# A change to a kernel

A Trainium2 kernel in Tile. Each change is traced through the code before it is run; then its result is given, and at the end why.

## The inputs

From the reference program:

~~~python
D_MODEL = 1024
BATCH = 1
SEQ = 512
DEPTH = 2
GRID_W = 64
CTX_LEN = 256
HEAD_DIM = 64
NA_HEADS = 8
NA_WIDTH = NA_HEADS * HEAD_DIM
WIN_R = 8
WIN_C = 16
GQA_Q_HEADS = 8
GQA_KV_HEADS = 2
GQA_GROUP = GQA_Q_HEADS // GQA_KV_HEADS
GQA_WIDTH = GQA_Q_HEADS * HEAD_DIM
GQA_KV_WIDTH = GQA_KV_HEADS * HEAD_DIM
Q_BLOCK = 128
ROPE_THETA = 10000.0
ROT_AXIS = HEAD_DIM // 2
EPS = 1e-6
SPLIT_SIZES = (NA_WIDTH, NA_WIDTH, GQA_KV_WIDTH, GQA_KV_WIDTH,
               NA_WIDTH, GQA_WIDTH, NA_WIDTH, GQA_WIDTH, D_MODEL, D_MODEL)
KV_COLS = 2 * NA_WIDTH + 2 * GQA_KV_WIDTH
IN_COLS = sum(SPLIT_SIZES)
kernel_name = "hybrid_na_gqa_prefix_dit"
_drawn_inputs = setup_inputs
def setup_inputs(seed: int = 0) -> dict:
    key = jax.random.key(seed)
    ks = jax.random.split(key, 16)
    f32 = jnp.float32
    nrm = lambda k, shape, s: jax.random.normal(k, shape, f32) * s
    return {
        "x": nrm(ks[0], (BATCH, SEQ, D_MODEL), 1.0),
        "c": nrm(ks[1], (BATCH, D_MODEL), 1.0),
        "ctx": nrm(ks[2], (BATCH, CTX_LEN, D_MODEL), 1.0),
        "c_ctx": nrm(ks[3], (D_MODEL,), 1.0),
        "w_ada": nrm(ks[4], (DEPTH, D_MODEL, 3 * D_MODEL), D_MODEL ** -0.5),
        "b_ada": nrm(ks[5], (DEPTH, 3 * D_MODEL), 0.02),
        "norm_g": 1.0 + nrm(ks[6], (DEPTH, D_MODEL), 0.05),
        "w_in": nrm(ks[7], (DEPTH, D_MODEL, IN_COLS), D_MODEL ** -0.5),
        "q_norm_a": 1.0 + nrm(ks[8], (DEPTH, HEAD_DIM), 0.05),
        "k_norm_a": 1.0 + nrm(ks[9], (DEPTH, HEAD_DIM), 0.05),
        "q_norm_b": 1.0 + nrm(ks[10], (DEPTH, HEAD_DIM), 0.05),
        "k_norm_b": 1.0 + nrm(ks[11], (DEPTH, HEAD_DIM), 0.05),
        "rpb": nrm(ks[12], (DEPTH, NA_HEADS, 2 * WIN_R - 1, 2 * WIN_C - 1), 0.1),
        "w_o_a": nrm(ks[13], (DEPTH, NA_WIDTH, D_MODEL), NA_WIDTH ** -0.5),
        "w_o_b": nrm(ks[14], (DEPTH, GQA_WIDTH, D_MODEL), GQA_WIDTH ** -0.5),
        "w_out": nrm(ks[15], (DEPTH, D_MODEL, D_MODEL), D_MODEL ** -0.5),
    }
def setup_inputs(seed=0):
    import zlib
    import numpy as np
    out = dict(_drawn_inputs(seed))
    spreads = {}
    factors = {'b_ada': 3.645,
     'norm_g': 3.98,
     'q_norm_a': 8.0,
     'k_norm_a': 8.0,
     'q_norm_b': 8.0,
     'k_norm_b': 8.0,
     'rpb': 8.0}
    for name, (base, spread) in spreads.items():
        noise = np.random.default_rng([zlib.crc32(name.encode()), seed]).standard_normal(out[name].shape)
        drawn = base * np.exp(spread * noise) if base else spread * noise
        out[name] = __import__('jax').numpy.asarray(drawn.astype(out[name].dtype))
    for name, factor in factors.items():
        out[name] = (out[name] * factor).astype(out[name].dtype)
    return out
~~~

## The kernel

This version passes the check below. Parts that the changes do not touch are left out, as marked.

~~~python
from contextlib import ExitStack
import concourse.bass as bass
import concourse.tile as tile
from concourse import mybir
from concourse._compat import with_exitstack
F32 = mybir.dt.float32
F32R = mybir.dt.float32r
BF16 = mybir.dt.bfloat16
AF = mybir.ActivationFunctionType
ALU = mybir.AluOpType
AX = mybir.AxisListType.X
DM = 1024
NLAT = 512
NCTX = 256
NTOK = NLAT + NCTX
HD = 64
GRID_W = 64
ROWS = 8
# ... lines 19 to 30 stand in the diff
XB, RX = 6, 2
C_AK, C_AV, C_BKV, C_AQ, C_BQ, C_AZ, C_BZ, C_GA, C_GB = (
    0, 512, 1024, 1280, 1792, 2304, 2816, 3328, 4352)
def R(ap):
    return ap.bitcast(F32R)
def F(ap):
    return ap.bitcast(F32)
@with_exitstack
def hybrid_kernel(es: ExitStack, tc, x, ctx, cvec, w_ada, w_ada0, small, gvec, w_in, w_o_a, w_o_b, w_out,
                  bias_int, bias_edge, rope, ident_d, out):
    nc = tc.nc
    V, S, G, T = nc.vector, nc.scalar, nc.gpsimd, nc.tensor
    cp = es.enter_context(tc.tile_pool(name="cp", bufs=1))
    bigp = es.enter_context(tc.tile_pool(name="bigp", bufs=9))
    wp = es.enter_context(tc.tile_pool(name="wp", bufs=8))
    sp = es.enter_context(tc.tile_pool(name="sp", bufs=3))
    ztp = es.enter_context(tc.tile_pool(name="ztp", bufs=2))
    drp = es.enter_context(tc.tile_pool(name="drp", bufs=1, space=bass.MemoryType.DRAM))
    uid = [0]
    def nm(s):
        uid[0] += 1
        return f"{s}_{uid[0]}"
    def big(name):
        return bigp.tile([128, 3072], F32, tag="big", name=nm(name))
    pm = {}
    def ps_pool(stack, kind, bufs, cols):
        pool = tc.tile_pool(name=nm("ps" + kind), bufs=bufs, space=bass.MemoryType.PSUM, reuse_waits="tile")
        pm[kind] = (stack.enter_context(pool), cols)
    ps_pool(es, "f", 1, 512)
    ps_pool(es, "t", 2, 512)
    es.callback(lambda: pm["es"].close())
    def open_ps(x=0, **kinds):
        if "es" in pm:
            pm["es"].close()
        pm["es"] = ExitStack()
        pm["n"], pm["i"] = x + 1, 0
        if x:
            kinds["x"] = (x, 512)
        for kind, (bufs, cols) in kinds.items():
            ps_pool(pm["es"], kind, bufs, cols)
    def psw(n=512, kind="w"):
        if kind == "w":
            kind = "f" if pm["i"] % pm["n"] == 0 else "x"
            pm["i"] += 1
        pool, cols = pm[kind]
        return pool.tile([128, cols], F32, tag=kind, name=nm("ps" + kind))[:, :n]
# ... lines 77 to 88 left out
    open_ps(x=5)
# ... lines 90 to 101 left out
    def load_x(t):
        xt = npool.tile([128, DM], F32, tag="x", name=nm("x"), bufs=XB)
        nc.sync.dma_start(xt, x_src(t))
        xts0.append(xt)
# ... lines 106 to 108 left out
    G.memset(ehalf, -0.5)
    cth = stp.tile([16, 128], F32, name="cth")
    S.activation(cth, crow, AF.Tanh, scale=0.5)
    csl = stp.tile([16, 128], F32, name="csl")
    V.scalar_tensor_tensor(csl, cth, 1.0, crow, ALU.add, ALU.mult)
# ... lines 114 to 118 left out
    pt = psw(16, "t")
    T.transpose(pt, csl, ident[0:16, 0:16])
    V.tensor_copy(scol[:, :, 0:2], pt.rearrange("p (v k) -> p k v", v=2))
    gcol = cp.tile([128, 68], F32, name="gcol")
    pt = psw(68, "t")
    T.transpose(pt, stg, ident[0:68, 0:68])
    V.tensor_copy(gcol, pt)
    bsc = cp.tile([128, 2, 8], F32, name="bsc")
    V.tensor_scalar(bsc, gcol[:, 0:32].rearrange("p (l a k) -> p l a k", l=2, a=2)[:, :, 1, :], 1.0, None, ALU.add)
# ... lines 128 to 131 left out
        return wp.tile([128, 512], F32, tag="raw", name=nm("raw"), bufs=3)
    def mod_finish(l, sums, k0, k1):
# ... lines 134 to 136 left out
        V.tensor_tensor(sh, sums[:, 0].rearrange("p k v -> p v k"), row(gcol[:, 16 * l + k0:16 * l + k1]), ALU.add)
        V.tensor_tensor(sc, sums[:, 1].rearrange("p k v -> p v k"), row(bsc[:, l, k0:k1]), ALU.add)
        V.tensor_tensor(sc, sc, row(g32[:, l, k0:k1]), ALU.mult)
    def ada_load(q, pool):
        ws = []
        for h in range(2):
# ... lines 143 to 145 left out
            ws.append(w)
        return ws
    def ada_part(q, ws, pool):
        pt = psw(512, "t")
        for h, w in enumerate(ws):
            for j in range(4):
                T.matmul(pt[32 * j:32 * j + 32], scol[:, 4 * h + j, :], w[:, j, :], start=h == 0, stop=h == 1)
        row = pool.tile([128, 512], F32, tag="row", name=nm("row"), bufs=1)
        S.copy(row, pt)
        pt = psw(512, "t")
        for f in range(4):
            T.transpose(pt[:, 128 * f:128 * f + 128], row[:, 128 * f:128 * f + 128], ident)
        sums = pool.tile([128, 2, 2, 2], F32, tag="sums", name=nm("sums"))
        V.tensor_reduce(sums.rearrange("p a f v -> p (a f) v"),
                        pt.rearrange("p (f j v) -> p f v j", f=4, j=4)[:, :, 0:2, :], AX, ALU.add)
        mod_finish(0, sums, 2 * q, 2 * q + 2)
    def ada_steps(l, tiles, halves, nv, pool):
        cb = {}
        def load(h):
            cb[h] = pool.tile([128, 2, 512], F32, tag="cb", name=nm("cb"), bufs=1)
            for v in range(nv):
                src = cd[8 * v + 4 * h:8 * v + 4 * h + 4].rearrange("k p -> (k p)").unsqueeze(0)
                nc.sync.dma_start(cb[h][:, v, :], src.to_broadcast([128, 512]))
        def load_tile(h, i):
            cb["w"] = pool.tile([128, 512], F32, tag="rawb", name=nm("rawb"), bufs=2)
            nc.sync.dma_start(cb["w"], w_ada[l, h, i])
        def dot(h, i, v):
            if v == 0:
                load_tile(h, i)
            w = cb["w"]
            o = w if v == nv - 1 else pool.tile([128, 512], BF16, tag="junk", name=nm("junk"), bufs=1)
            behind(ON_DVE, lambda: V.tensor_tensor_reduce(o, w, cb[h][:, v, :], 1.0, 0.0, ALU.mult, ALU.add,
                                                          asum[:, i, h, v:v + 1]))
        res = []
        for h in halves:
            res += [lambda h=h: load(h)] + [lambda h=h, i=i, v=v: dot(h, i, v) for i in tiles for v in range(nv)]
        return res
# ... lines 183 to 201 left out
    def make_hx(l, t, xt, hx, pool):
# ... lines 203 to 210 left out
        for h in range(2):
# ... lines 212 to 214 left out
            for k in range(4):
                kk = 4 * h + k
                S.activation(full[:, kk, :], pt[:, 128 * k:128 * k + 128], AF.Identity,
                             bias=modc[:, l, v, kk:kk + 1], scale=modc[:, l, v, 8 + kk:9 + kk])
            hi = hx[0][h].rearrange("p (k n) -> p k n", k=4)[:, :, 128 * t:128 * t + 128]
            lo = hx[1][h].rearrange("p (k n) -> p k n", k=4)[:, :, 128 * t:128 * t + 128]
# ... lines 221 to 226 left out
        S.activation(junk, xt, AF.Square, accum_out=ss)
# ... lines 228 to 235 left out
    def start_mod(k, yT, hx, cuts):
        d = yT[k // 4].rearrange("p (k n) -> p k n", k=4)[:, k % 4, :]
        hi, lo = hx_k(hx, 0, k), hx_k(hx, 1, k)
# ... lines 239 to 245 left out
    def load_w(src, col0, n, nk, lo_eng, k0=0, own=None, bufs=8):
        pool, x = (wp, "") if own is None else (own, "x")
        res = []
        for k in range(k0, k0 + nk):
            raw = raw_tile()
            nc.sync.dma_start(raw[:, :n], src[128 * k:128 * k + 128, col0:col0 + n])
            hi = pool.tile([128, 512], F32R, tag="whi" + x, name=nm("whi"), bufs=bufs)
            S.copy(hi[:, :n], raw[:, :n])
            lo = pool.tile([128, 512], F32R, tag="wlo" + x, name=nm("wlo"), bufs=bufs)
# ... lines 255 to 258 left out
    def load_w2(src, col0, nk, lo_eng):
        res = []
        for i in range(nk // 2):
# ... lines 262 to 264 left out
            hi = wp.tile([128, 512], F32R, tag="whi", name=nm("whi"), bufs=8)
            S.copy(hi, raw)
            lo = wp.tile([128, 512], F32R, tag="wlo", name=nm("wlo"), bufs=8)
# ... lines 268 to 276 left out
        T.matmul(ps, lhs[0], rhs[0], start=first, stop=False)
        T.matmul(ps, lhs[0], rhs[1], start=False, stop=False)
        T.matmul(ps, lhs[1], rhs[0], start=False, stop=last)
    def tok_mm(ps, w, n, a, t, k0, k1):
        for k in range(k0, k1):
            hi, lo = a(0, k), a(1, k)
# ... lines 283 to 285 left out
        ps = psw(n)
# ... lines 287 to 289 left out
    def chan_proj(w, f, a, n0, n1, evac):
        ps = psw(n1 - n0)
        nk = len(w)
        for k in range(nk):
            hi, lo = a(0, k), a(1, k)
# ... lines 295 to 297 left out
    def start_mods(q):
        cuts = (0, 256, 512, 768) if q == 0 else (0, 768)
# ... lines 300 to 302 left out
    hp = {"late": [], "lag": 0}
    def behind(engine, fn):
        ins = nc.cur_bb.bb.instructions
        n = len(ins)
        last = next(i.name for i in ins[::-1] if i.engine == engine)
        fn()
        for i in nc.cur_bb.bb.instructions[n:]:
            if i.engine == engine:
                tc.add_manual_dep(i, last, mybir.DependencyInfo(
                    mybir.DependencyClass.NoSync, mybir.DependencyReason.DATA), reason="program order")
                last = i.name
# ... lines 314 to 316 left out
    def run(fill, n):
        for _ in range(min(n, len(fill))):
            fill.pop(0)()
# ... lines 320 to 331 left out
    def turn(y, npair, dst, t, perm, g):
# ... lines 333 to 343 left out
        else:
            c0 = 128 * t + (64 if perm and t < 4 else 0)
# ... lines 346 to 351 left out
    def evac_na(dst, perm, g, bufs=2, copy=None):
        def f(t, ps):
            y = hp["p"].tile([128, 512], F32, tag="y", name=nm("y"), bufs=bufs)
            if copy is not None:
                copy(t)(y, ps)
                ps = y
            rs = head_rstd(ps, 8)
            mul_heads(y, ps, rs, 8)
            to_channels(y, 4, dst, t, perm, g)
        return f
    def split_v(ps, hi, lo, hi_src=None):
        S.copy(R(hi), ps)
        V.tensor_tensor(R(lo), ps, hi, ALU.subtract)
    def evac_va(dsts):
        def f(t, ps):
            d = dsts[t // 3].rearrange("p (t n) -> p t n", t=3)[:, t % 3, :]
            d = d.rearrange("p (r q d) -> p r q d", q=4, d=64)
            s = ps.rearrange("p (r e d) -> p r e d", e=2, d=64)
            hi, lo = d[:, :, 0:4:3, :], d[:, :, 1:3, :]
            split_v(s, hi, lo)
        return f
    def rope_heads(npair, ps, rs, ta, tb, dst, t):
        nh, n = 2 * npair, 128 * npair
        y = hp["p"].tile([128, 512], F32, tag="ry", name=nm("ry"), bufs=2)
        mul_heads(y[:, :n], ps, rs, nh)
        r = hp["p"].tile([128, n], F32, tag=f"rr{npair}", name=nm("rr"), bufs=4 if npair == 1 else 3)
# ... lines 378 to 380 left out
        if tb is not None:
            G.tensor_tensor(yv, yv, tb.unsqueeze(1).to_broadcast([128, nh, 64]), ALU.mult)
            rg = r[:, :n].rearrange("p (g s j) -> p g s j", s=2, j=16)
            yg = y[:, :n].rearrange("p (g s j) -> p g s j", s=2, j=16)
            V.tensor_tensor(rg, rg, yg[:, :, ::-1, :], ALU.add)
        to_channels(r, npair, dst, t, False, None)
    def layer(l, hx, nxt, mid):
        first = l == 0
        ntok = NTOK if first else NLAT
        qt = 6 if first else 4
        a_hx = lambda part, k: hx_k(hx, part, k)
        spans = [(0, 512), (512, 768)] if first else [(0, 512)]
        W = w_in[l]
        nv = 2 if first else 1
        def gate_steps(halves, pool):
            return (ada_steps(l, range(16, 24), halves, nv, pool)
                    + ([lambda: ada_gate(l, nv)] if 1 in halves else []))
        gq = gcol[:, 48 + 2 * l:49 + 2 * l]
        gk = cp.tile([128, 1], F32, name=nm("gk"))
        V.tensor_scalar(gk, gcol[:, 49 + 2 * l:50 + 2 * l], 8.0, None, ALU.mult)
        att = {}
        def fill_chunks(col0, dst, spill, silu, eng):
            def evac(f, n0, n1, ps):
                if spill is None:
# ... lines 405 to 407 left out
                S.activation(d, ps, AF.Tanh, scale=0.5)
                if silu:
                    V.scalar_tensor_tensor(d, d, 1.0, ps, ALU.add, ALU.mult)
                if spill is not None:
                    nc.sync.dma_start(spill[:, f, n0:n1], d)
            res = []
            for i in range(2):
                st = {}
                def ld(i=i, st=st):
                    st["w"] = load_w2(W, col0 + 256 * i, KT, eng)
                res.append((ld, [lambda f=f, n0=n0, n1=n1, i=i, st=st:
                                 chan_proj(st["w"], f, a_hx, n0, n1, lambda f, a, b, ps: evac(2 * i + f, a, b, ps))
                                 for f in range(2) for n0, n1 in spans]))
            return res
        def in_order(chunks):
            res = [ld for ld, _ in chunks[:2]]
            for i, (_, pieces) in enumerate(chunks):
                res += pieces
                if i + 2 < len(chunks):
                    res.append(chunks[i + 2][0])
            return res
# ... lines 429 to 436 left out
        def hilo(src, dst, fs):
            sv = src.rearrange("p (f n) -> p f n", f=4)
            for f in fs:
                S.copy(R(dst[0][:, f, :ntok]), sv[:, f, :ntok])
                G.tensor_tensor(R(dst[1][:, f, :ntok]), sv[:, f, :ntok], dst[0][:, f, :ntok], ALU.subtract)
        def load_tg(c):
            nc.sync.dma_start(tg[c].rearrange("p (f n) -> p f n", f=4)[:, :, :ntok], gs[c][:, :, :ntok])
        def o_chunks(br, prepare, evac):
            src = (w_o_a if br == "a" else w_o_b)[l]
            act = lambda part, k: gated[br][part][:, k, :]
            res = []
            for i in range(4):
                st = {}
                def ld(i=i, st=st):
                    st["w"] = load_w2(src, 256 * i, 4, mix_lo)
                pieces = [lambda f=f, n0=n0, n1=n1, i=i, st=st:
                          chan_proj(st["w"], f, act, n0, n1, lambda f, a, b, ps: evac(2 * i + f, a, b, ps))
                          for f in range(2) for n0, n1 in spans]
                res.append((ld, ([prepare] if i == 0 and prepare else []) + pieces))
            return res
        def prepare():
            gated["a"] = hilo_tiles("ga")
            hilo(za, gated["a"], range(4))
# ... lines 460 to 464 left out
        def evac_a(f, n0, n1, ps):
            a = tg_part(0, f, n0, n1)
            V.scalar_tensor_tensor(a, a, 1.0, ps, ALU.add, ALU.mult)
        bgp_es = ExitStack()
        kav = big("ka").rearrange("p (j n) -> p j n", j=4)
        if first:
            w, pss = [], [psw() for t in range(6)]
            for q in range(4):
                if q == 0:
                    mid(0, lambda: w.extend(load_w(W, C_AK, 512, 2, mix_lo)))
                if q < 3:
                    mid(q + 1, lambda: w.extend(load_w(W, C_AK, 512, 2, mix_lo, 2 * q + 2)))
                start_mods(q)
                for t in range(6):
                    tok_mm(pss[t], w, 512, a_hx, t, 2 * q, 2 * q + 2)
            es_n.close()
            st_es.close()
            hp["p"] = bgp_es.enter_context(tc.tile_pool(name=f"cp{l}", bufs=1, reuse_waits="tile"))
            ev = evac_na(kav, False, gk, 5, lambda t: V.tensor_copy if t % 2 else S.copy)
            for t in range(5):
                ev(t, pss[t])
            hp["lag"] = 4
            bg = ada_steps(1, range(16), (0,), 2, hp["p"])
        else:
            hp["p"] = bgp_es.enter_context(tc.tile_pool(name=f"cp{l}", bufs=1, reuse_waits="tile"))
            w = load_w(W, C_AK, 512, KT, mix_lo)
            hp["lag"] = 2
            for t in range(6):
                tok_proj(w, 512, a_hx, t, evac_na(kav, False, gk, 4))
            bg = gate_steps((0, 1), hp["p"])
            run(bg, 1)
        per_bg = -(-len(bg) // (2 + qt))
        va = [big("va0"), big("va1")]
        w = load_w(W, C_AV, 512, KT, mix_lo)
        for t in range(6):
            tok_proj(w, 512, a_hx, t, evac_va(va))
            if first:
                if t == 0:
                    ev(5, pss[5])
                hp["lag"] = max(2, hp["lag"] - (t > 0))
            if t > 2:
                run(bg, per_bg)
        qav = big("qa").rearrange("p (j n) -> p j n", j=4)
        w = load_w(W, C_AQ, 512, KT, mix_lo, own=hp["p"])
        za = big("za")
        fill = fill_chunks(C_AZ, lambda: za, None, True, mix_lo) + fill_chunks(C_BZ, None, zs, True, mix_lo)
        gates = []
        for c in range(4):
            gates += g_chunks(c)
        fill = in_order(fill + gates[:n_na])
        run(fill, 2)
        for t in range(qt):
            tok_proj(w, 512, a_hx, t, evac_na(qav, True, gq, 5 if first else 4))
            run(bg, per_bg)
        run(bg, len(bg))
        for i in range(PRE_NA * len(spans)):
            run(fill, 1)
# ... lines 522 to 524 left out
        if True:
            def softmax_tail(p, n, r, pieces, eng=None):
                V.reciprocal(r, r)
                for i, (c0, c1) in enumerate(pieces):
                    if eng is None:
                        V.tensor_scalar(p[:, c0:c1], p[:, c0:c1], r[:, i:i + 1], 0.5, ALU.mult, ALU.mult)
                    else:
                        G.tensor_scalar(r[:, i:i + 1], r[:, i:i + 1], 0.5, None, ALU.mult)
                        G.tensor_tensor(p[:, c0:c1], p[:, c0:c1],
                                        r[:, i:i + 1].to_broadcast([128, c1 - c0]), ALU.mult)
            def transpose_split(blocks, n0=0, n1=512):
                pt = psw(512, "t")
                for src, c0 in blocks:
                    if c0 is None:
                        T.transpose(pt.rearrange("p (s n) -> p s n", n=64)[:, 0:8:7, :], src, ident)
                    else:
                        T.transpose(pt[:, c0:c0 + 128], src, ident)
                hi = att["p"].tile([128, 512], F32R, tag="pth", name=nm("pth"), bufs=att["nt"])
                lo = att["p"].tile([128, 512], F32R, tag="ptl", name=nm("ptl"), bufs=att["nt"])
                S.copy(hi[:, n0:n1], pt[:, n0:n1])
                V.tensor_tensor(lo[:, n0:n1], pt[:, n0:n1], F(hi[:, n0:n1]), ALU.subtract)
                return hi, lo
            def head_out(po, e, dst):
                n = dst.shape[-1]
                m, o = 64 * e, 64 * (1 - e)
                t1 = att["p"].tile([128, 512], F32, tag="ho", name=nm("ho"), bufs=1)
                S.copy(t1[m:m + 64, :n], po[o:o + 64, :n])
                V.tensor_tensor(t1[m:m + 64, :n], po[m:m + 64, :n], t1[m:m + 64, :n], ALU.add)
                G.tensor_tensor(dst, dst, t1[m:m + 64, :n], ALU.mult)
            def rows(a, half):
                return a[64 * half:64 * half + 64]
            def stage_k(src, e, kh, kl):
                k = rows(src, e)
                V.tensor_copy(rows(kh, e), k)
                S.copy(rows(kh, 1 - e), k)
# ... lines 560 to 587 stand in the diff
                p = p_tile()
                r = sp.tile([128, 2], F32, tag="r", name=nm("r"), bufs=8)
                for i in range(2):
                    S.activation(p[:, 256 * i:256 * i + 256], pss[:, 256 * i:256 * i + 256], AF.Exp,
                                 bias=mx[:, i:i + 1], accum_out=r[:, i:i + 1])
                softmax_tail(p, 512, r, [(0, 256), (256, 512)])
                return p
            def ctx_values(p, vsl, dst, e):
                hi, lo = transpose_split(
                    [(p[:, 256 * i + 128 * k:256 * i + 128 * k + 128], 256 * k + 128 * i)
                     for k in range(2) for i in range(2)])
                po = psw(256, "v")
                for k in range(2):
                    T.matmul(po, vsl(4 + k), hi[:, 256 * k:256 * k + 256], start=k == 0, stop=False)
                    T.matmul(po, vsl(4 + k), lo[:, 256 * k:256 * k + 256], start=False, stop=k == 1)
# ... lines 603 to 617 stand in the diff
            V.memset(bedg[:, 1], 0.0)
            for e in (0, 2):
                V.memset(bedg[0:64, e, 128:256], NEG)
                V.memset(bedg[64:128, e, 0:128], NEG)
            def load_bias(h):
                e = 2 * (h % 2)
                nc.sync.dma_start(bint[:, e], bias_int[l, h])
                for i in range(2):
                    nc.sync.dma_start(bedg[64 * i:64 * i + 64, e, 128 * i:128 * i + 128],
                                        bias_edge[l, h, 64 * i:64 * i + 64])
# ... lines 628 to 662 stand in the diff
                def vsl(t):
                    d = va[t // 3].rearrange("p (t n) -> p t n", t=3)[:, t % 3, :]
                    return R(d[:, 128 * h:128 * h + 128])
                po = psw(512, "v")
                for k in range(2):
                    c0 = 256 + 128 * k
                    hi, lo = transpose_split(
                        [(pe[:, c0:c0 + 128], None)]
                        + [(pp[:, c0:c0 + 128], 64 + 128 * i) for i, pp in enumerate((p0, p1, p2))])
                    T.matmul(po, vsl(4 + k), hi, start=k == 0, stop=False)
                    T.matmul(po, vsl(4 + k), lo, start=False, stop=False)
                hi, lo = transpose_split([(pe[:, 0:128], None), (p0[:, 0:128], 64), (p0[:, 128:256], 192),
                                          (p1[:, 0:128], 320)], 0, 448)
                for a in (hi, lo):
                    T.matmul(po[:, 0:192], vsl(0), a[:, 0:192], start=False, stop=False)
                    T.matmul(po[:, 64:320], vsl(1), a[:, 192:448], start=False, stop=False)
                hi, lo = transpose_split([(pe[:, 128:256], None), (p1[:, 128:256], 64), (p2[:, 0:128], 192),
                                          (p2[:, 128:256], 320)], 64, 512)
                for a in (hi, lo):
                    T.matmul(po[:, 192:448], vsl(2), a[:, 64:320], start=False, stop=False)
                    T.matmul(po[:, 320:512], vsl(3), a[:, 320:512], start=False, stop=a is lo)
# ... lines 684 to 724 stand in the diff
            hp["p"] = bp_es.enter_context(tc.tile_pool(name=f"bp{l}", bufs=2, reuse_waits="tile"))
            tabs = hp["p"].tile([128, 2, 2, 4, 64], F32, name=nm("tabs"), bufs=1)
            cosn = hp["p"].tile([128, 512], F32, tag="cosn", name=nm("cosn"), bufs=1)
            cosn = cosn.rearrange("p (a t n) -> p a t n", a=2, t=4)
            nc.sync.dma_start(cosn, rope)
            gbc = hp["p"].tile([128, 2, 64], F32, name=nm("gbc"), bufs=1)
            nc.sync.dma_start(gbc, gvec[:, 128 * l:128 * l + 128].to_broadcast([128, 128]))
            V.tensor_scalar(gbc[:, 1, :], gbc[:, 1, :], 8.0, None, ALU.mult)
            def make_tabs(i):
                for j in range(2):
# ... lines 735 to 738 left out
            kbv = hp["p"].tile([128, 1, 768], F32, name=nm("kb"), bufs=1)
            gk = R(big("gk")).rearrange("p (a n) -> p a n", a=4)
            gkt = [(gk[:, 2 * e], gk[:, 2 * e + 1]) for e in range(2)]
            def evac_bkv(t, ps):
# ... lines 743 to 749 left out
                S.copy(R(d[:, :, 0, :]), s)
                S.copy(R(d[:, :, 2, :]), s)
                V.tensor_tensor(R(d[:, :, 1, :]), s, d[:, :, 0, :], ALU.subtract)
            bg = []
            w = load_w2(W, C_BKV, KT, mix_lo)
            w_q = load_w(W, C_BQ, 512, 4, bq_lo) + load_w(W, C_BQ, 512, 4, bq_lo, 4, hp["p"], 4)
            hp["lag"] = 3
            for t in range(6):
                tok_proj(w, 256, a_hx, t, evac_bkv)
                if t == 2:
                    behind(ON_DVE, lambda: make_tabs(0))
                run(bg, 1)
            hp["lag"] = 2
            qbv = big("qb").rearrange("p (j n) -> p j n", j=4)
            fill = in_order(gates[n_na:] + o_chunks("a", prepare, evac_a))
            run(fill, 2)
            def evac_bq(t, ps):
                rs = head_rstd(ps, 8)
                if t < 4:
                    rope_heads(4, ps, rs, tabs[:, 0, 0, t], tabs[:, 0, 1, t], qbv, t)
                else:
                    rope_heads(4, ps, rs, gbc[:, 0, :], None, qbv, t)
            for t in range(qt):
                tok_proj(w_q, 512, a_hx, t, evac_bq)
                run(bg, 2)
                if t in STAGE_T:
                    e = STAGE_T.index(t)
                    stage_k(kbv[:, 0, :], e, gkt[e][0], gkt[e][1])
            zb = big("zb")
            for i in range(PRE_GQ * len(spans)):
# ... lines 780 to 803 stand in the diff
                    return R(vb[:, t, kv, 64 * e:64 * e + 128])
                po = psw(512, "v")
                for k in range(6):
                    hi, lo = transpose_split([(pp[:, 128 * k:128 * k + 128], 128 * i)
                                              for i, pp in enumerate(ps_)])
                    T.matmul(po, vsl(k), hi, start=k == 0, stop=False)
                    T.matmul(po, vsl(k), lo, start=False, stop=k == 5)
# ... lines 811 to 829 stand in the diff
            extra = lambda name: mp.tile([128, 3072], F32, tag="extra", name=nm(name))
            gv = mp.tile([128, nv, DM], F32, tag="gate", name=nm("gate"), bufs=1)
            for v in range(nv):
                src = gd[l][8 * v:8 * v + 8].rearrange("k p -> (k p)").unsqueeze(0)
                nc.sync.dma_start(gv[:, v, :], src.to_broadcast([128, DM]))
            hilo(zb, gated["b"], [3])
            mg = []
            def evac_b(f, n0, n1, ps):
                a, b = tg_part(0, f, n0, n1), tg_part(1, f, n0, n1)
                V.scalar_tensor_tensor(b, b, 1.0, ps, ALU.add, ALU.mult)
                V.tensor_tensor(a, a, b, ALU.add)
                hi, lo = [m[:, f % 4, n0:n1] for m in mg[f // 4]]
                S.copy(R(hi), a)
                V.tensor_tensor(R(lo), a, hi, ALU.subtract)
            chunks = o_chunks("b", None, evac_b)
            chunks[0][0]()
            for i in range(4):
                if i < 3:
                    chunks[i + 1][0]()
                if i % 2 == 0:
                    mg.append(hilo_tiles("m"))
                for piece in chunks[i][1]:
                    piece()
            nt = 6 if first else 4
            xv = [a.rearrange("p (t n) -> p t n", t=3) for a in (big("xt0"), extra("xt1"))]
            xts = []
            for t in range(nt):
                xt = xv[t // 3][:, t % 3, :]
                nc.sync.dma_start(xt, x_src(t) if first else xs1[128 * t:128 * t + 128, :])
                xts.append(xt)
            a_m = lambda part, k: mg[k // 4][part][:, k % 4, :]
            bg = ada_steps(1, range(16), (1,), 2, mp) + [lambda: ada_mod(1)] if first else []
            run(bg, 1)
            per_bg = -(-len(bg) // nt)
            for n in range(2):
                w = load_w(w_out[l], 512 * n, 512, KT, mix_lo)
                def evac_o(t, ps, n=n):
# ... lines 867 to 870 left out
                    V.tensor_tensor(xt[:, cs], xt[:, cs], t1, ALU.add)
                    if not first:
                        nc.sync.dma_start(o_lat[16 * t:16 * t + 16][:, :, cs], xt[:, cs])
                    elif n == 1:
                        if t < 4:
                            nc.sync.dma_start(xs1[128 * t:128 * t + 128, :], xt)
                        late.append(lambda: make_hx(1, t, xt, nxt(), mp))
                late = []
                for t in range(nt):
                    tok_proj(w, 512, a_m, t, evac_o)
                    run(bg, per_bg)
                    run(late, len(late) - 1)
                run(late, len(late))
    ada_w = {}
    def start_part(q, load):
# ... lines 886 to 897 left out
        ada_part(q, ada_w.pop(q), npool)
# ... lines 899 to 908 left out
_INS = ['x', 'ctx', 'cvec', 'w_ada', 'w_ada0', 'small', 'gvec', 'w_in', 'w_o_a', 'w_o_b', 'w_out',
        'bias_int', 'bias_edge', 'rope', 'ident']
_OUTS = [((1, 512, 1024), 'float32')]
def _layout(inputs):
    import numpy as np
    d = {k: np.asarray(v) for k, v in inputs.items()}
    rpb = d.pop('rpb')
    d['cvec'] = np.concatenate([d['c'].reshape(8, 128), d['c_ctx'].reshape(8, 128)])
# ... lines 917 to 920 left out
    norms = [np.concatenate([d[n][l], d[n][l]])[None] for l in range(2) for n in ('q_norm_a', 'k_norm_a')]
    d['small'] = np.concatenate([d['b_ada'][:, :2048].reshape(32, 128), d['norm_g'].reshape(16, 128)] + norms
                                + [d['b_ada'][:, 2048:].reshape(16, 128)])
    d['gvec'] = np.concatenate([d[n][l] for l in range(2) for n in ('q_norm_b', 'k_norm_b')])[None]
    qc, qr = np.arange(128) // 8, np.arange(128) % 8
    kc, kr = np.arange(256) // 8, np.arange(256) % 8
# ... lines 927 to 929 left out
    d['bias_int'] = np.where(inside, rpb[:, :, ro, np.where(inside, du, 0) + 7], np.float32(NEG))
    co = kc[None, :128] - qc[:, None] + 15
    co[64:] = kc[None, :128] - (qc[64:, None] - 8) + 7
    d['bias_edge'] = rpb[:, :, ro[:, :128], co]
    half = 16
    inv = (1.0 / (np.float32(10000.0) ** (np.arange(half, dtype=np.float32) / np.float32(half)))).astype(np.float32)
    tok = np.arange(NLAT)
    row, col = (tok % 8).astype(np.float32), (tok // 8).astype(np.float32)
    cs, sn = [], []
    for pos in (row, col):
        ang = pos[:, None] * inv[None, :]
        cc, ss = np.cos(ang).astype(np.float32), np.sin(ang).astype(np.float32)
        cs += [cc, cc]
        sn += [ss, -ss]
    tab = np.stack([np.concatenate(cs, 1), np.concatenate(sn, 1)])
    d['rope'] = np.ascontiguousarray(tab.reshape(2, 4, 128, 64).transpose(2, 0, 1, 3))
    d['ident'] = np.eye(128, dtype=np.float32)
    return d
def kernel(**inputs):
# ... lines 949 to 956 left out
    for name in _INS:
        a = _np.ascontiguousarray(inputs[name])
        arrays[f"in_{name}_dram"] = a
        args.append(nc.dram_tensor(f"in_{name}_dram", a.shape, _mybir.dt.from_np(a.dtype), kind="ExternalInput").ap())
    for i, (shape, dtype) in enumerate(_OUTS):
        dt = _mybir.dt.from_np(_np.dtype(dtype))
        args.append(nc.dram_tensor(f"out_{i}_dram", shape, dt, kind="ExternalOutput").ap())
# ... lines 964 to 968 left out
~~~

## The check

Each version is built for the chip and then run in the instruction-level simulator with its race detector on. The run must end, and the outputs must be finite and agree with the reference within bounds. A version can fail by a data race, a semaphore race, a deadlock, NaN or inf, wrong values, a read of memory that it has not written, or a refusal by the build. The simulator fills memory that was never written with NaN and refuses most reads of bytes that still belong to an earlier tile. Tile gives a tile its slot at its first write; tiles of one tag take their slots in the order in which the code first writes them, while other ready work may be reordered; a deadlock over slots is found when the kernel is built. The race detector takes semaphore waits and drains, with what follows from them, as order. Queue order serves between TensorE's matmuls and transposes, except in the row-tile case below; on another engine it does not order a compute instruction's write after an earlier compute instruction's read, whatever the distance. It also counts as data races, when nothing orders them, two engines on one PSUM bank and 32-partition quadrant, reads included; two matmuls from different row tiles of one tiling mode into one bank and quadrant; and two Pool instructions in which different Q7 cores both read or both write the same 16 partitions, the cores being counted from each operand's start partition. A wait on an engine's compute instruction covers its earlier compute instructions. Most reads of SBUF or PSUM bytes last written under another tensor's name are refused, padding included.

## Change 1, to the kernel above

~~~diff
--- before.py
+++ after.py
@@ -19,12 +19,13 @@
 KT = DM // 128
 EPS = 1e-6
 NEG = -1.0e30
-NP_NA = (9, 12)
+NP_NA = (7, 8)
 STAGE_T = (1, 2)
 NP_GQ = (10, 11)
 NT_NA, NT_GQ = 2, 2
 NA_POOL = (1, 3)
 GQ_POOL = (1, 3)
+NS_GQ = 1
 GATES = (3, 3)
 PRE_NA, PRE_GQ = 1, 2
 ON_PE, ON_DVE = mybir.EngineType.PE, mybir.EngineType.DVE
@@ -560,28 +561,34 @@
                 G.tensor_tensor(rows(kl, e), k, F(rows(kh, e)), ALU.subtract)
                 S.copy(rows(kl, 1 - e), F(rows(kl, e)))
             def stage_pair(src, n, tag, eng):
-                hi = att["p"].tile([128, n], F32R, tag=tag + "h", name=nm(tag + "h"), bufs=1)
-                lo = att["p"].tile([128, n], F32R, tag=tag + "l", name=nm(tag + "l"), bufs=1)
+                hi = att["p"].tile([128, n], F32R, tag=tag + "h", name=nm(tag + "h"), bufs=att["ns"])
+                lo = att["p"].tile([128, n], F32R, tag=tag + "l", name=nm(tag + "l"), bufs=att["ns"])
                 S.copy(hi, src[:, :n])
                 eng.tensor_tensor(lo, src[:, :n], F(hi), ALU.subtract)
                 return hi, lo
-            def pair_scores(ps, q, i, k, cuts):
+            def products(ps, q, k, e, i, cuts):
+                res = []
                 for c0, n, sl in cuts:
                     for m, (a, b) in enumerate(((0, 0), (0, 1), (1, 0))):
-                        for e in range(2):
-                            o = ps[e][:, c0:c0 + n]
-                            r = sl(rows(k[b], e))
-                            if len(r.shape) > 2:
-                                o = o.rearrange("p (s n) -> p s n", s=r.shape[1])
-                            T.matmul(o, rows(q[a], e)[:, 128 * i:128 * i + 128], r, start=m == 0, stop=m == 2)
+                        o, r = ps[:, c0:c0 + n], sl(rows(k[b], e))
+                        if len(r.shape) > 2:
+                            o = o.rearrange("p (s n) -> p s n", s=r.shape[1])
+                        res.append((n, lambda o=o, r=r, a=a, m=m: T.matmul(
+                            o, rows(q[a], e)[:, 128 * i:128 * i + 128], r, start=m == 0, stop=m == 2)))
+                return res
+            def abreast(lists):
+                put, had = (lambda fn: fn()), [0] * len(lists)
+                while any(lists):
+                    i = min((i for i in range(len(lists)) if lists[i]), key=lambda i: had[i])
+                    n, fn = lists[i].pop(0)
+                    had[i] += n
+                    put(fn)
+                    put = lambda fn: behind(ON_PE, fn)
             def cut(a, b):
                 return lambda k: k[:, a:b]
-            def ctx_scores(q, k):
-                pss = [ps_score() for e in range(2)]
-                for i in range(2):
-                    pair_scores([a[:, 256 * i:256 * i + 256] for a in pss], q, 4 + i, k,
-                                [(0, 256, cut(512, 768))])
-                return [ctx_probs(a) for a in pss]
+            def ctx_products(ps, q, k, e):
+                return [p for i in range(2) for p in products(ps[:, 256 * i:256 * i + 256], q, k, e, 4 + i,
+                                                              [(0, 256, cut(512, 768))])]
             def ctx_probs(pss):
                 mx = sp.tile([128, 2], F32, tag="mx", name=nm("mx"), bufs=8)
                 V.tensor_reduce(mx, pss.rearrange("p (i n) -> p i n", i=2), AX, ALU.max, negate=True)
@@ -603,15 +610,13 @@
                 head_out(po, e, dst)
             def p_tile():
                 return att["p"].tile([128, att["w"]], F32, tag="p", name=nm("p"), bufs=att["np"])
-            def ps_score(n=512):
-                return psw(n, "s")
-            def open_att(name, width, n_p, n_t):
+            def open_att(name, width, n_p, n_t, n_s):
                 st = ExitStack()
                 att["p"] = st.enter_context(tc.tile_pool(name=name, bufs=2, reuse_waits="tile"))
-                att["w"], att["np"], att["nt"] = width, n_p, n_t
+                att["w"], att["np"], att["nt"], att["ns"] = width, n_p, n_t, n_s
                 return st
-            open_ps(s=(4, 512), v=(1, 512))
-            na_es = open_att(f"na{l}", 512, NP_NA[l], NT_NA)
+            open_ps(x=1, s=(1, 1024), v=(2, 512))
+            na_es = open_att(f"na{l}", 512, NP_NA[l], NT_NA, 2)
             bint = att["p"].tile([128, 3, 256], F32, tag="bint", name=nm("bint"), bufs=1)
             bedg = att["p"].tile([128, 3, 256], F32, tag="bedg", name=nm("bedg"), bufs=1)
             V.memset(bint[:, 1], 0.0)
@@ -628,35 +633,31 @@
             def key_first(a, e):
                 a = a.rearrange("p (s n) -> p s n", s=2)
                 return a[:, ::-1, :] if e else a
-            def na_scores(j, q, k):
-                for e in range(2):
-                    load_bias(2 * j + e)
-                ps_ = [[], []]
-                for i in range(4):
-                    pss = [ps_score() for e in range(2)]
-                    if i == 0:
-                        pair_scores(pss, q, i, k, [(0, 128, cut(0, 128)), (128, 384, cut(384, 768))])
-                    else:
-                        o = 128 * (i - 1)
-                        step = 512 - o
-                        def sl(k, o=o, step=step):
-                            a = k[:, o:o + 256]
-                            return bass.AP(tensor=a.tensor, offset=a.offset,
-                                           ap=[a.ap[0], [step, 2], [1, 256]])
-                        pair_scores(pss, q, i, k, [(0, 512, sl)])
-                    for e in range(2):
-                        p = p_tile()
-                        mx = sp.tile([128, 2], F32, tag="mx", name=nm("mx"), bufs=8)
-                        V.tensor_tensor_reduce(key_first(p[:, :512], e), key_first(pss[e], e),
-                                               (bedg if i == 0 else bint)[:, e:e + 2], -1.0, 3e38,
-                                               ALU.add, ALU.min, mx[:, 0:1])
-                        r = sp.tile([128, 2], F32, tag="r", name=nm("r"), bufs=8)
-                        S.activation(p[:, :512], p[:, :512], AF.Exp, bias=mx[:, 0:1], scale=-1.0,
-                                     accum_out=r[:, 0:1])
-                        softmax_tail(p, 512, r[:, 0:1], [(0, 512)], G if i in NA_POOL else None)
-                        ps_[e].append(p)
-                        run(att["bg"], 1)
-                return ps_
+            def na_stage(j):
+                return (stage_pair(qav[:, j, :], 768 if first else 512, "q", V),
+                        stage_pair(kav[:, j, :], 768, "k", G))
+            def na_products(h, i, q, k, ps):
+                e = h % 2
+                if i == 0:
+                    load_bias(h)
+                    return products(ps, q, k, e, i, [(0, 128, cut(0, 128)), (128, 384, cut(384, 768))])
+                o = 128 * (i - 1)
+                def sl(k):
+                    a = k[:, o:o + 256]
+                    return bass.AP(tensor=a.tensor, offset=a.offset, ap=[a.ap[0], [512 - o, 2], [1, 256]])
+                return products(ps, q, k, e, i, [(0, 512, sl)])
+            def na_probs(h, i, ps):
+                e = h % 2
+                p = p_tile()
+                mx = sp.tile([128, 2], F32, tag="mx", name=nm("mx"), bufs=8)
+                V.tensor_tensor_reduce(key_first(p[:, :512], e), key_first(ps, e),
+                                       (bedg if i == 0 else bint)[:, e:e + 2], -1.0, 3e38,
+                                       ALU.add, ALU.min, mx[:, 0:1])
+                r = sp.tile([128, 2], F32, tag="r", name=nm("r"), bufs=8)
+                S.activation(p[:, :512], p[:, :512], AF.Exp, bias=mx[:, 0:1], scale=-1.0,
+                             accum_out=r[:, 0:1])
+                softmax_tail(p, 512, r[:, 0:1], [(0, 512)], G if i in NA_POOL else None)
+                return p
             def na_values(h, ps_):
                 pe, p0, p1, p2 = ps_
                 e = h % 2
@@ -684,41 +685,49 @@
                 zv = za.rearrange("p (f n) -> p f n", f=4)
                 head_out(po, e, zv[64 * e:64 * e + 64, h // 2, 0:512])
                 return vsl
-            def pipeline(fill, spread, scores_of, values_of, last=None, bg=[]):
-                n = len(fill)
-                prev = None
-                def step(h):
-                    run(fill, len(fill) - (n - n * min(h + 1, spread) // spread))
-                for j in range(4):
-                    att["bg"] = bg if j > 1 or pm["n"] == 1 else []
-                    st = scores_of(j)
-                    for e in range(2):
-                        if prev is not None:
-                            values_of(2 * j - 2 + e, prev)
-                        step(2 * j + e)
-                    prev = st
-                values_of(6, prev)
+            def attend(fill, spread, n, stage, products_of, probs_of, values_of, last=None, bg=[]):
+                per, lag, nf = (5 if first else 4), 2, len(fill)
+                staged, probs, ready = {}, {h: [] for h in range(8)}, []
+                def values():
+                    h = ready.pop(0)
+                    values_of(h, probs.pop(h))
+                for s in range(4 * per + lag):
+                    att["bg"] = bg if s > 2 * per or pm["n"] == 1 else []
+                    todo = [divmod(s - lag * e, per) + (e,) for e in range(2) if 0 <= s - lag * e < 4 * per]
+                    w = 512 if n <= 512 else 1024
+                    bank = psw(2 * w, "s")
+                    lists = []
+                    for j, i, e in todo:
+                        if i == e == 0:
+                            staged[j] = stage(j)
+                        ps = bank[:, w * e:w * e + (n if i < 4 else 512)]
+                        lists.append(ctx_products(ps, *staged[j], e) if i == 4 else
+                                     products_of(2 * j + e, i, *staged[j], ps))
+                    abreast(lists)
+                    for j, i, e in todo:
+                        h = 2 * j + e
+                        ps = bank[:, w * e:w * e + (n if i < 4 else 512)]
+                        probs[h].append(ctx_probs(ps) if i == 4 else probs_of(h, i, ps))
+                        run(att["bg"], 1)
+                        if i == per - 1:
+                            ready.append(h)
+                            if len(ready) == 2:
+                                values()
+                            run(fill, len(fill) - (nf - nf * min(h + 1, spread) // spread))
                 if last is not None:
                     run(fill, len(fill))
                     last()
                 run(bg, len(bg))
-                values_of(7, prev)
+                values()
                 run(fill, len(fill))
-            def na_first(j):
-                k = stage_pair(kav[:, j, :], 768, "k", G)
-                q = stage_pair(qav[:, j, :], 768 if first else 512, "q", V)
-                ps_ = na_scores(j, q, k)
-                return ps_, ctx_scores(q, k) if first else None
             def values_of(dst, f):
-                def g(h, st):
-                    e = h % 2
-                    vsl = f(h, st[0][e])
+                def g(h, ps_):
+                    vsl, e = f(h, ps_[:4]), h % 2
                     if first:
                         zv = dst.rearrange("p (f n) -> p f n", f=4)
-                        ctx_values(st[1][e], vsl, zv[64 * e:64 * e + 64, h // 2, 512:768], e)
+                        ctx_values(ps_[4], vsl, zv[64 * e:64 * e + 64, h // 2, 512:768], e)
                 return g
-            bg = gate_steps((0,), att["p"]) if first else []
-            pipeline(fill, 9, na_first, values_of(za, na_values), bg=bg)
+            attend(fill, 9, 512, na_stage, na_products, na_probs, values_of(za, na_values))
             na_es.close()
             open_ps(x=5)
             bp_es = ExitStack()
@@ -780,24 +789,21 @@
                 run(fill, 1)
                 turn_late(1 if i == 0 else 0)
             bp_es.close()
-            gq_es = open_att(f"gq{l}", 768, NP_GQ[l], NT_GQ)
-            open_ps(s=(2, 1024), v=(1, 512))
+            gq_es = open_att(f"gq{l}", 768, NP_GQ[l], NT_GQ, NS_GQ)
+            open_ps(s=(1, 2048), v=(1, 512))
             nc.sync.dma_start(zb.rearrange("p (f n) -> p f n", f=4)[:, :, :ntok], zs[:, :, :ntok])
-            def gq_scores(q, k):
-                ps_ = [[], []]
-                for i in range(4):
-                    pss = [ps_score(768) for e in range(2)]
-                    pair_scores(pss, q, i, k, [(0, 512, cut(0, 512)), (512, 256, cut(512, 768))])
-                    for e in range(2):
-                        p = p_tile()
-                        mx = sp.tile([128, 2], F32, tag="mx", name=nm("mx"), bufs=8)
-                        V.tensor_reduce(mx[:, 0:1], pss[e], AX, ALU.max, negate=True)
-                        r = sp.tile([128, 2], F32, tag="r", name=nm("r"), bufs=8)
-                        S.activation(p, pss[e], AF.Exp, bias=mx[:, 0:1], accum_out=r[:, 0:1])
-                        softmax_tail(p, 768, r[:, 0:1], [(0, 768)], G if i in GQ_POOL else None)
-                        ps_[e].append(p)
-                        run(att["bg"], 1)
-                return ps_
+            def gq_stage(j):
+                return stage_pair(qbv[:, j, :], 768 if first else 512, "q", V), gkt[j // 2]
+            def gq_products(h, i, q, k, ps):
+                return products(ps, q, k, h % 2, i, [(0, 512, cut(0, 512)), (512, 256, cut(512, 768))])
+            def gq_probs(h, i, ps):
+                p = p_tile()
+                mx = sp.tile([128, 2], F32, tag="mx", name=nm("mx"), bufs=8)
+                V.tensor_reduce(mx[:, 0:1], ps, AX, ALU.max, negate=True)
+                r = sp.tile([128, 2], F32, tag="r", name=nm("r"), bufs=8)
+                S.activation(p, ps, AF.Exp, bias=mx[:, 0:1], accum_out=r[:, 0:1])
+                softmax_tail(p, 768, r[:, 0:1], [(0, 768)], G if i in GQ_POOL else None)
+                return p
             def gq_values(h, ps_):
                 e, kv = h % 2, h // 4
                 def vsl(t):
@@ -811,19 +817,14 @@
                 zv = zb.rearrange("p (f n) -> p f n", f=4)
                 head_out(po, e, zv[64 * e:64 * e + 64, h // 2, 0:512])
                 return vsl
-            def gq_first(j):
-                k = gkt[j // 2]
-                q = stage_pair(qbv[:, j, :], 768 if first else 512, "q", V)
-                ps_ = gq_scores(q, k)
-                return ps_, ctx_scores(q, k) if first else None
             def early():
                 for c in (1, 3):
                     tg[c] = big("tg")
                     load_tg(c)
                 gated["b"] = hilo_tiles("gb")
                 hilo(zb, gated["b"], range(3))
-            bg = gate_steps((1,), att["p"]) if first else []
-            pipeline(fill, 8, gq_first, values_of(zb, gq_values), early, bg)
+            bg = gate_steps((0, 1), att["p"]) if first else []
+            attend(fill, 8, 768, gq_stage, gq_products, gq_probs, values_of(zb, gq_values), early, bg)
             gq_es.close()
         with tc.tile_pool(name=f"mrg{l}", bufs=1, reuse_waits="tile") as mp:
             open_ps(x=5)
~~~

### Trace

1. The hunks in order.
 - Constants: `NP_NA = (9, 12)` becomes `(7, 8)`, and `NS_GQ = 1` is new.
 - `stage_pair`: the tags `qh`, `ql`, `kh`, `kl` take `bufs=att["ns"]` instead of 1.
 - `pair_scores` and `ctx_scores` become `products`, `abreast` and `ctx_products`. Matmuls become lists of closures, and all but the first of a step go through `behind(ON_PE, fn)`.
 - `open_att` takes `n_s`. NA opens `open_ps(x=1, s=(1, 1024), v=(2, 512))` and stages with 2 buffers.
 - `na_scores` splits into `na_products` and `na_probs`, and `na_stage` takes over the staging of `na_first`.
 - `pipeline` becomes `attend`, with a lag of two steps between the even and odd head and one `s` tile per step.
 - `gate_steps` leaves NA. GQ now runs `gate_steps((0, 1), ...)`.
 - GQ opens `s=(1, 2048), v=(1, 512)` and stages with `NS_GQ`.

2. PSUM space. `f` holds 1 bank and `t` holds 2. NA adds x 1, s 1024 fp32 = 4 KiB = 2 banks, and v 2, so 3+1+2+2 = 8. GQ adds s 2048 fp32 = 8 KiB = 4 banks and v 1, so 3+4+1 = 8. Both fit the 8 banks exactly.

3. Do the two row tiles share a bank? Head parity `e` reads `rows(..., e)`, which is partitions 0-63 or 64-127, so the parities are two row tiles. The output is `bank[:, w * e:...]`. In NA w = 512, so e=0 takes the first 2 KiB bank and e=1 the second. In GQ n = 768 gives w = 1024, so e=0 takes banks 0-1 and e=1 banks 2-3. The ctx case keeps 512 columns from `w * e`, inside one bank of its own parity. No matmul crosses a bank: GQ cuts at 0-512 and 512-768. The Trainium skill forbids different row tiles in one bank at once; `w * e` keeps them apart.

4. Do the start flags clear an open group? Within one list each group of three m values is complete before the next cut begins, since `lists[i].pop(0)` keeps list order and the later closures are pinned. For NA i=0 the group 0-128 ends before 128-512 starts with `start=m == 0`. The skill says `first_mm` clears bits and not data, so the finished columns stay. The ctx pair of 256 columns is the same. The interleaved parity is in another bank. Closed.

5. Late binding. In `products` the lambda binds o, r, a, m by default arguments; q, i and e are parameters of that call. In `na_products`, `sl` closes over that call's own `o` and is applied at once. `put = lambda fn: behind(ON_PE, fn)` is correct as well. Closed.

6. Unwritten halves. At s=0 and s=1 only e=0 is in `todo`, so the e=1 half is not written; `probs_of` runs only over `todo`, so it is not read. Closed.

7. NA layer 0 p slots: per = 5, lag = 2, 7 slots. First writes in order: s=0 h0i0; s=1 h0i1; s=2 h0i2, h1i0; s=3 h0i3, h1i1; s=4 h0i4, h1i2; s=5 h2i0, h1i3; s=6 h2i1, h1i4. `values()` for head 0 is written only at s=6, when `len(ready) == 2`, after 12 p tiles. Does it jam at 7? The first seven tiles hold all five of head 0, with h1i0 and h1i1. Head 0's transposes need only those five and do not go through `behind`, so they are ready work that can move ahead of h1i2. They release five slots. Then h1i2, h2i0, h1i3, h2i1, h1i4 make seven live with all of head 1, which is released in turn. Middle trip, s=7 to 9: h2i2, h3i0, h2i3, h3i1, h2i4 join h2i0 and h2i1, again seven with head 2 complete. It closes with nothing to spare.

8. NA staging with two buffers. `staged[j] = stage(j)` runs at s = 5j. stage(1) at s=5 takes the second slot while head 1 still reads stage(0) at s=5 and s=6. stage(2) at s=10 needs stage(0) released, and its last reader is at s=6. Closed. In layer 1, per = 4: stage(1) at s=4, head 1's last read at s=5, stage(2) at s=8. Closed.

9. SBUF. In NA layer 0 staging grows by 12 KiB, p falls by 2 x 2 KiB, and the gate tiles leave (`cb` 4 KiB, `rawb` 4 KiB, `junk` 1 KiB), a net of about -1 KiB. In layer 1 staging grows by 10 KiB and p falls by 8 KiB: +2 KiB. The printed NA tiles of layer 1 come to 16 (p) + 20 (staging) + 6 (bias) + 8 (pth, ptl) + 2 (ho) = 52 KiB, below the 55 KiB that layer 0's old NA pool held. In GQ the gate tags were already present. No space failure shows.

10. GQ staging. The pool is opened by `open_att(f"gq{l}", 768, NP_GQ[l], NT_GQ, NS_GQ)`, so `att["ns"]` is 1. `gq_stage` calls `stage_pair(qbv[:, j, :], ..., "q", V)`, so `qh` and `ql` have one slot each. Does any step need two different j values of q at once? In layer 0, per = 5:
 - s=4: e=0 gives divmod(4, 5) = (0, 4), e=1 gives divmod(2, 5) = (0, 2). Both use staged[0].
 - s=5: e=0 gives (1, 0), so `staged[1] = stage(1)`; e=1 gives divmod(3, 5) = (0, 3), which reads staged[0].
 - s=6: e=0 gives (1, 1), which reads staged[1]; e=1 gives (0, 4), ctx products, which read staged[0].
 So q of pair 0 has readers at s=5 and s=6, after pair 1's q must be written.

11. Can the scheduler move the late readers ahead? `S.copy(hi, src[:, :n])` of stage(1) is the first write of the second `qh` tile and waits for the release of the first, which needs every access of it, the s=6 matmuls included. At s=5 `abreast` picks the first list on a tie (`had` is [0, 0]), so the first matmul issued is pair 1's and reads the new `qh`. Head 1's i=3 matmuls follow through `behind(ON_PE, fn)` and cannot pass it.

12. Would dropping that pin free them? The s=6 matmuls of head 1 write the s=6 `s` tile. `s=(1, 2048)` gives one slot, so that tile waits for the s=5 tile's release, which needs pair 1's matmuls of s=5, which need the new `qh`. The cycle is: `qh`(1) write, `qh`(0) release, head 1's s=6 scores, `s` slot, pair 1's s=5 scores, `qh`(1). It closes on every order, since both tags have a single slot.

13. Remaining places. GQ layer 1 has per = 4: stage(1) at s=4, while head 1 reads staged[0] at s=4 and s=5; the same cycle. The keys `gkt` are not from this pool and do not matter. GQ p has 10 slots against a need of 7, by step 7's count. `ps_[:4]` and `ps_[4]` match the order of i appended. The gate steps in GQ use the same single `cb` in sequence and add no cycle.

14. Weighing. PSUM banks, accumulation groups and the tight NA p count close. The single `q` buffer in GQ under a lag of two steps does not: it is certain on every schedule and arises in layer 0's GQ, at the stage of the second head pair. Nothing earlier is found to fail. The forecast is a slot deadlock, found when the kernel is built.

Verdict before the run: it deadlocks (chance of passing: 4 in 100).

### Result

The version deadlocked.

~~~text
DeadlockException: Deadlock detected!
Tile qh_962_4490 (needed by I-4492, InstTensorCopy from kernel.py::566) is waiting for a slot of tag 'qh' of pool 'gq0' (bufs=1); all of that tag's slots are held by qh_902_4214.
Tile cb_1096_5107 (needed by I-5108, InstDMACopy from kernel.py::169) is waiting for a slot of tag 'cb' of pool 'gq0' (bufs=1); all of that tag's slots are held by cb_907_4231.
Tile rawb_979_4557 (needed by I-4558, InstDMACopy from kernel.py::172) is waiting for a slot of tag 'rawb' of pool 'gq0' (bufs=2); all of that tag's slots are held by rawb_959_4485, rawb_970_4522.
Tile pst_1055_4898 (needed by I-4899, InstMatmult from kernel.py::542) is waiting for a slot of tag 't' of pool 'pst_2' (bufs=2); all of that tag's slots are held by pst_1049_4876, pst_1052_4887.
Tile whi_1453_6776 (needed by I-6777, InstTensorCopy from kernel.py::254) is waiting for a slot of tag 'whi' of pool 'wp' (bufs=8); all of that tag's slots are held by whi_1406_6441, whi_1409_6447, whi_1412_6453, whi_1415_6459, whi_1424_6535, whi_1427_6541, whi_1434_6615, whi_1437_6621.
Tile raw_1461_6792 (needed by I-6793, InstDMACopy from kernel.py::252) is waiting for a slot of tag 'raw' of pool 'wp' (bufs=3); all of that tag's slots are held by raw_1452_6774, raw_1455_6780, raw_1458_6786.
If the tiles on a line above must be live at the same time, raise bufs= for their tag or give some of them another tag.
  line 965, in kernel: with _tile.TileContext(nc, schedule_with_timeline_sim=True) as tc:
~~~

## Trying a fix

Steps 10 to 12 found it: `qh_962_4490` is pair 1's q in pool `gq0`, and `qh_902_4214` is pair 0's, holding the one slot that `NS_GQ = 1` gives. The `cb` and `rawb` lines follow from it. Two slots are needed; two fewer `p` tiles in layer 0 pay for them.

~~~diff
--- before.py
+++ after.py
@@ -22,9 +22,9 @@
 NP_NA = (7, 8)
 STAGE_T = (1, 2)
-NP_GQ = (10, 11)
+NP_GQ = (8, 11)
 NT_NA, NT_GQ = 2, 2
 NA_POOL = (1, 3)
 GQ_POOL = (1, 3)
-NS_GQ = 1
+NS_GQ = 2
 GATES = (3, 3)
 PRE_NA, PRE_GQ = 1, 2
~~~

Two slots hold both pairs' q, and pair 2's stage comes at s=10, after pair 0's last read at s=6. Layer 0 adds 6 KiB of staging and drops 6 KiB of `p`, so the pool stays at about 55 KiB; layer 1 grows 4 KiB to about 51. Eight `p` slots cover the seven needed. The remaining risk is SBUF space, or a later fault that the deadlock hid. Chance of passing: 84 in 100.

The patched version passed the check.

The run confirms that two `qh` and `ql` slots end the deadlock, that eight `p` slots suffice in layer 0, and that both layers fit. It does not show whether ten `p` slots would have fitted as well, and the patched version was not run on a chip. The patch cures the fault and keeps the change; it gives up two `p` slots of slack in layer 0's GQ. `NS_GQ` also mends layer 1's GQ.

## Why change 1 failed

The deciding rule, which the message applies, is that when all of a tag's slots are held, a new tile of the tag waits until an earlier one releases a slot, so tiles live together need separate slots. Before the change one q slot was enough: `pair_scores` issued both heads of a pair together, and `ctx_scores` followed before the next pair was staged. The lag of two steps in `attend` took that protection away.

On a chip. The build stops while the instructions are being ordered, so no program exists and nothing reaches a chip.

The trace in hindsight. The forecast was right. Step 10 decided it, with step 11 closing the cycle through the pin and step 12 through the single `s` slot even without the pin.

Recounted: 8 PSUM banks in both phases, 7 live `p` tiles in NA layer 0, and a net of -1 KiB there, all as written.

The passing run settles what the trace left tight. The patched version keeps `NP_NA = (7, 8)`, so step 7's count holds. Step 9's layer 1 total covers printed tiles only, but that pool fitted. Step 13's layer 1 cycle (`per` = 4, `stage(1)` at s=4, last old read at s=5) follows from the code and was not run alone; `NS_GQ = 2` serves both layers.

To carry over. When a change staggers two consumers of a staged operand, list by step which generations are read at once and give the operand's tag that many slots, unless the late reads of the old generation can be moved ahead of the new one's first write. To judge that, follow the order edges on the late reader and its own output slot, since either can close the cycle.
